# A change to a kernel

A Trainium2 kernel in Tile. Each change is traced through the code before it is run; then its result is given, and at the end why.

## The inputs

From the reference program:

~~~python
D_MODEL = 1024
BATCH = 1
SEQ = 256
DEPTH = 2
PLE_DIM = 256
MIX_WIDTH = D_MODEL
RET_HEAD_DIM = 128
RET_HEADS = (MIX_WIDTH // 2) // RET_HEAD_DIM
RET_WIDTH = RET_HEADS * RET_HEAD_DIM
MOBA_HEAD_DIM = 128
MOBA_HEADS = (MIX_WIDTH - RET_WIDTH) // MOBA_HEAD_DIM
MOBA_WIDTH = MOBA_HEADS * MOBA_HEAD_DIM
SPLIT_SIZES = [RET_WIDTH] * 4 + [MOBA_WIDTH] * 4
IN_WIDTH = sum(SPLIT_SIZES)
RET_CHUNK = 128
MOBA_BLOCK = 256
MOBA_TOPK = 3
MOBA_Q_CHUNK = 64
N_BUCKETS = 32
MAX_DISTANCE = 2048
ROPE_THETA = 10000.0
EPS = 1e-6
NEG_INF = -1e30
kernel_name = "hymba_retention_moba_hybrid"
_drawn_inputs = setup_inputs
def setup_inputs(seed: int = 0) -> dict:
    key = jax.random.key(seed)
    ks = jax.random.split(key, 12)
    f = jnp.float32
    nrm = jax.random.normal
    return {
        "x": nrm(ks[0], (BATCH, SEQ, D_MODEL), f),
        "p": nrm(ks[1], (DEPTH, BATCH, SEQ, PLE_DIM), f),
        "norm_g": 1.0 + 0.02 * nrm(ks[2], (DEPTH, D_MODEL), f),
        "w_in": nrm(ks[3], (DEPTH, D_MODEL, IN_WIDTH), f) * D_MODEL ** -0.5,
        "ret_norm_g": 1.0 + 0.02 * nrm(ks[4], (DEPTH, RET_WIDTH), f),
        "q_norm_g": 1.0 + 0.02 * nrm(ks[5], (DEPTH, MOBA_HEAD_DIM), f),
        "k_norm_g": 1.0 + 0.02 * nrm(ks[6], (DEPTH, MOBA_HEAD_DIM), f),
        "rel_bias": 0.5 * nrm(ks[7], (N_BUCKETS, MOBA_HEADS), f),
        "w_out": nrm(ks[8], (DEPTH, MIX_WIDTH, D_MODEL), f) * MIX_WIDTH ** -0.5,
        "w_ple": nrm(ks[9], (DEPTH, PLE_DIM, D_MODEL), f) * PLE_DIM ** -0.5,
        "ple_norm_g": 1.0 + 0.02 * nrm(ks[10], (DEPTH, D_MODEL), f),
        "w_ple_gate": nrm(ks[11], (DEPTH, D_MODEL, D_MODEL), f) * D_MODEL ** -0.5,
    }
def setup_inputs(seed=0):
    import zlib
    import numpy as np
    out = dict(_drawn_inputs(seed))
    spreads = {}
    factors = {'ret_norm_g': 5.927,
     'q_norm_g': 8.0,
     'k_norm_g': 8.0,
     'ple_norm_g': 4.621,
     'rel_bias': 5.015}
    for name, (base, spread) in spreads.items():
        noise = np.random.default_rng([zlib.crc32(name.encode()), seed]).standard_normal(out[name].shape)
        drawn = base * np.exp(spread * noise) if base else spread * noise
        out[name] = __import__('jax').numpy.asarray(drawn.astype(out[name].dtype))
    for name, factor in factors.items():
        out[name] = (out[name] * factor).astype(out[name].dtype)
    return out
~~~

## The kernel

This version passes the check below. Parts that the changes do not touch are left out, as marked.

~~~python
import collections
import math
from contextlib import ExitStack
import numpy as np
import concourse.bass as bass
import concourse.tile as tile
from concourse import mybir
from concourse._compat import with_exitstack
F32 = mybir.dt.float32
F32R = mybir.dt.float32r
U16 = mybir.dt.uint16
AF = mybir.ActivationFunctionType
ALU = mybir.AluOpType
AX = mybir.AxisListType
P = 128
D = 1024
S = 256
MT = S // P
KT = D // P
DEPTH = 2
H = 4
DH = 128
GW = 512
PLE = 256
N_BUCKETS = 32
MAX_DISTANCE = 2048
ROPE_THETA = 10000.0
EPS = 1e-6
NEG_INF = -1e30
RQ, RK, RV, RZ, MQ, MK, MV, MZ = range(8)
ORDER = (MQ, MK, RQ, RK, MZ, MV, RV, RZ)
WARM = 9
SPAN = 384
C_ROT = 0
C_DEC = MT * 2 * DH
C_END = C_DEC + H * 256
BLOCK = GW + S
Q_NG = 0
Q_RG = Q_NG + DEPTH * KT
Q_QG = Q_RG + DEPTH * H
Q_KG = Q_QG + DEPTH
Q_END = Q_KG + DEPTH
FIRST = 2 * S + Q_END
EARLY = {0: FIRST, "late": S, ("K", 0): GW, 1: BLOCK, ("K", 1): GW, **{k: BLOCK for k in range(2, KT)}}
PE, ACT, DVE, POOL, SP = range(5)
ROW = 0.227
LANES, LINE = 4, 4
TILE = 12 * ROW
HOP = 0.15
TURN = 0
AHEAD = 1.6
U_BUFS, W_BUFS, T_BUFS = 3, 2, 3
BUFS = dict(T=T_BUFS, V=1, G=1, PS=1)
S_BUFS, H_BUFS = 8, 5
LIFT = {("gen", 38): 4.0, ("rope", 3): -7.0, ("gen", 4): -4.0, ("gate", 1): 1.0, ("hr1", 3): 2.0}
class Chain:
    count = collections.Counter()
    def __init__(self, gen, key, at):
        self.gen, self.key, self.ready, self.done, self.on = gen, key, at, False, None
        self.name = gen.__name__, Chain.count[gen.__name__]
        Chain.count[gen.__name__] += 1
        self.next()
    def due(self):
        return (self.key() if callable(self.key) else self.key) + LIFT.get(self.name, 0.0)
    def next(self):
        try:
            self.want = next(self.gen)
        except StopIteration:
            self.want, self.done = None, True
class Mark:
    done, ready = False, 0.0
class Flow:
    def __init__(self, slots):
        self.clock = {PE: 0.0, ACT: 3.0, DVE: 1.0, POOL: 1.0, SP: 0.7}
        self.dma = 0.0
        self.live = []
        self.free_at = {k: [0.0] * n for k, n in slots.items()}
        self.lent, self.lending = [], False
        self.loaded, self.after_turn = 0.0, False
        self.end = 0.0
    def begin(self, gen, key, at=None):
        c = Chain(gen, key, self.clock[PE] + HOP if at is None else at)
        if not c.done:
            self.live.append(c)
        return c
    def reach(self, mark):
        mark.done, mark.ready = True, self.end
    def soon(self, slack):
        return self.clock[PE] + slack
    def can(self, c):
        eng, cost, take, after, mb = c.want
        r = c.ready if c.on in (None, eng) else c.ready + HOP
        for w in after:
            if not w.done:
                return None
            r = max(r, w.ready + HOP)
        for s in take:
            if not self.free_at[s]:
                return None
            r = max(r, min(self.free_at[s]))
        if mb is None:
            return r
        r = max(r, self.dma - self.backlog())
        if mb and callable(c.key) and r < c.due():
            for o in self.live:
                if o.want[0] == SP and o.want[4] == TURN:
                    t = self.can(o)
                    if t is not None and t < r + AHEAD:
                        r = max(r, t + 1.3)
        return r
    def backlog(self):
        return 9.0 if self.dma < 14 else 1.6 if self.dma < 60 else 0.7
    def pick(self):
        by = {}
# ... lines 115 to 119 left out
        for eng, cs in by.items():
            start = max(self.clock[eng], min(r for r, _ in cs))
            if best is None or start < best[0]:
                best = start, eng, cs
# ... lines 124 to 127 left out
    def lay(self, start, c):
        eng, cost, take, after, mb = c.want
# ... lines 130 to 140 left out
        c.ready, c.on = self.end, eng
        if mb is not None:
# ... lines 143 to 145 left out
            self.after_turn = not mb
            self.dma = max(self.dma, start + (1.3 if mb else 1.0)) + (rate * mb if mb else 1.4)
            c.ready = self.dma + (0.9 if mb else 0.65)
            if mb:
                self.loaded = start
            else:
                c.ready += 0.75 * max(0.0, self.loaded + 2.6 - start)
        c.next()
        if c.done:
            self.live.remove(c)
    def free(self, name, at=None):
        self.free_at[name].append(self.end if at is None else at)
    def lend(self, *names):
        t = self.end + 1e-6 * len(self.lent)
        for n in names:
            t = max(t, min(self.free_at[n]))
            self.free_at[n].remove(min(self.free_at[n]))
        self.back(names, t)
    def back(self, names, at):
        if names is None:
            self.free("w", at)
        elif self.lending:
            at += 1e-7
            self.free("w", at)
            self.lent.append((at, names))
        else:
            for n in names:
                self.free(n, at)
    def run(self):
        while (p := self.pick()) is not None and p[0] <= self.clock[PE]:
            self.lay(*p)
    def row(self, us):
        self.run()
        self.clock[PE] += us
    def force(self):
        p = self.pick()
        assert p is not None, [c.want for c in self.live]
        self.lay(*p)
    def need(self, c):
        while not c.done:
            self.force()
        self.clock[PE] = max(self.clock[PE], c.ready + HOP)
    def take(self, name):
        while not self.free_at[name]:
            self.force()
        t = min(self.free_at[name])
        self.free_at[name].remove(t)
        self.clock[PE] = max(self.clock[PE], t)
    def drain(self):
        while self.live:
            self.force()
def ask(eng, cost, take=(), after=(), mb=None):
    return eng, cost, take, after, mb
@with_exitstack
def tile_hybrid_trunk(ctx: ExitStack, tc: tile.TileContext, early, x, pT, ple_g, rel_bias,
                      w_in, w_out, w_ple, w_gate, consts, out):
    nc = tc.nc
    E_ = mybir.EngineType
    ctx.enter_context(tc.manual_schedule(engines={E_.PE, E_.SP, E_.Activation, E_.DVE, E_.Pool}))
    def pool(name, bufs, space=None):
        kw = {} if space is None else {"space": space}
        return ctx.enter_context(tc.tile_pool(name=name, bufs=bufs, **kw))
    Chain.count.clear()
    flow = Flow(dict(wst=S_BUFS, w=H_BUFS, tmp=4, tok=3, u16=U_BUFS, w16=W_BUFS, T=T_BUFS, PS=1, V=1, G=1, K2=1, Q2=1, acc=4, mix=4))
    cp = pool("cp", 1)
    cq = pool("cq", 1)
    wst_p = pool("wst", S_BUFS)
    wh_p = pool("wh", H_BUFS)
    wl_p = pool("wl", H_BUFS)
    cr = pool("cr", 1)
    act_p = pool("act", 2)
    cs = pool("cs", 1)
    ct = pool("ct", 1)
    xp = pool("xp", 1)
    big = pool("big", T_BUFS)
    tmp_p = pool("tmp", 4)
    tok_p = pool("tok", 3)
    sm = pool("sm", 4)
    acc_p = pool("acc", 4, bass.MemoryType.PSUM)
    mix_p = pool("mix", 4, bass.MemoryType.PSUM)
    dram = pool("dram", 1, bass.MemoryType.DRAM)
    def small(n, name):
        return sm.tile([P, n], F32, name=name)
    par = cp.tile([P, Q_END], F32, name="par")
    warm = small(1, "warm")
    nc.vector.memset(warm, 0.0)
    nc.scalar.activation(warm, warm, AF.Tanh)
    ones = nc.const_aps.tensor(1.0, (P, GW), mybir.dt.bfloat16)
    ps0 = mix_p.tile([P, GW], F32, name="mix")
    for i in range(WARM):
        nc.tensor.matmul(ps0, ones[:, :P], ones, start=True, stop=True)
    flow.clock[PE] = 4.3
    x_t = xp.tile([P, MT, D], F32, name="x_t")
    cst = cp.tile([P, C_END], F32, name="cst")
    neghalf = cq.tile([P, 8], F32, name="neghalf")
    nc.vector.memset(neghalf, -0.5)
    rb = cr.tile([H, N_BUCKETS], F32, name="rb")
    cq.tile([P, 16], F32, name="gap")
    cs.tile([P, 48], F32, name="gap")
    ct.tile([P, 48], F32, name="gap")
    nc.scalar.dma_start(rb, rel_bias)
    qkg = cq.tile([P, DEPTH], F32, name="qkg")
    rot = cst[:, C_ROT:C_DEC].rearrange("p (m t d) -> p m t d", m=MT, t=2)
    dec = cst[:, C_DEC:C_END].rearrange("p (h n) -> p h n", h=H)
    tbias = cp.tile([P, H, S], F32, name="tb")
    def load(dst, src, mb, after=()):
        def gen():
            yield ask(SP, 0.45, after=after, mb=mb)
            nc.sync.dma_start(dst(), src())
            yield ask(SP, 0.0)
        return gen()
    class Stage:
        all, skip = [], 0
        def __init__(self, src):
            self.names = [None, None]
            self.i = len(Stage.all)
            Stage.all.append(self)
            self.parts = [None, None]
            self.chains = [None, None]
            self.src = src
            self.lead = [9.3] * 2
            if src is not None:
                for c in range(self.skip, 2):
                    self.chains[c] = flow.begin(self.gen(c), lambda c=c: due(2 * self.i + c) - self.lead[c], 0.0)
        def gen(self, c):
            yield ask(SP, 0.42, take=("wst",), mb=0.5)
            s = wst_p.tile([P, 2, GW], F32, name="wst")
            nc.sync.dma_start(s, self.src[:, 2 * c:2 * c + 2])
            self.lead[c] = 9.6
            yield ask(ACT, 0.955, take=("w",))
            self.names[c] = names = flow.got
            if names == ("K2",):
                both = big.tile([P, 2, 2, GW], F32R, name="K2", bufs=1)
                hi, lo = both[:, 0], both[:, 1]
            else:
                hi, lo = (big.tile([P, 2, GW], F32R, name=n, bufs=BUFS[n]) for n in names) if names else (
                    wh_p.tile([P, 2, GW], F32R, name="wh"), wl_p.tile([P, 2, GW], F32R, name="wl"))
            nc.scalar.copy(hi, s)
            self.lead[c] = 5.7
            yield ask(DVE, 1.135)
            nc.vector.tensor_tensor(lo, s, hi.bitcast(F32), op=ALU.subtract)
            self.parts[c] = [(hi[:, k], lo[:, k]) for k in range(2)]
            flow.free("wst")
        def part(self, c):
            now[0] = max(now[0], 2 * self.i + c)
            flow.need(self.chains[c])
            return self.parts[c]
        def free(self, c):
            flow.back(self.names[c], flow.clock[PE])
    now = [0]
    def due(i):
        return flow.clock[PE] + (i - now[0]) * TILE
    class Parts:
        def __init__(self):
            self.both = act_p.tile([P, KT, 2, S], F32R, name="a")
            self.hi, self.lo = self.both[:, :, 0], self.both[:, :, 1]
            self.made = {}
        def of(self, m, k):
            return (v[:, k, m * P:(m + 1) * P] for v in (self.hi, self.lo))
        def need(self, m, k):
            if (m, k) in self.made:
                flow.need(self.made.pop((m, k)))
    def columns(w, sl):
        t0, t1 = sl.start // P, sl.stop // P
        return bass.AP(tensor=w.tensor, offset=w.offset + (LANES - 1 - t0) * LINE,
                       ap=[w.ap[0], [-LINE, t1 - t0], [LANES * LINE, P // LINE], [1, LINE]])
    def lanes(w):
        return columns(w, slice(0, GW))
    def line_half(w, c0):
        return bass.AP(tensor=w.tensor, offset=w.offset + c0 + (LANES - 1) * LINE,
                       ap=[w.ap[0], [-LINE, LANES], [LANES * LINE, S // LANES // LINE], [1, LINE]])
    def mm3(ps, a, m, k, stage, kk, start, stop, cols=slice(0, GW)):
        a.need(m, k)
        wh, wl = stage.part(kk // 2)[kk % 2]
        ah, al = a.of(m, k)
        flow.row(3 * ROW * (cols.stop - cols.start) / GW)
        wh, wl = (lanes(w) if cols.stop - cols.start == GW else line_half(w, cols.start) for w in (wh, wl))
        nc.tensor.matmul(ps, ah, wh, start=start, stop=False)
        nc.tensor.matmul(ps, ah, wl, start=False, stop=False)
        nc.tensor.matmul(ps, al, wh, start=False, stop=stop)
    def bank(pool, name):
        flow.take(name)
        return pool.tile([P, GW], F32, name=name)
    groups = []
    def tick():
        while groups:
            conds, fn, banks, margin = groups[0]
            cs = [c for f in conds for c in f()]
            if any(c is None for c in cs) or not all(c.done and c.ready + margin <= flow.clock[PE] for c in cs):
                return
            if sum(t + (0 if conds else margin) <= flow.clock[PE] for t in flow.free_at["mix"]) < banks:
                return
            groups.pop(0)
            fn()
    def force_groups():
        while groups:
            conds, fn, *_ = groups.pop(0)
            for f in conds:
                for c in f():
                    flow.need(c)
            fn()
    a0 = Parts()
    gains = {}
    def early_block(key):
        at = sum(EARLY[k] for k in list(EARLY)[:list(EARLY).index(key)])
        return early[:, at:at + EARLY[key]]
    def first_block(k, home, at):
        b = home[:, at:at + BLOCK]
        w = b[:, :GW] if k else home[:, at:at + 2 * FIRST].rearrange("p (t n) -> p t n", t=2)[:, :, :S].rearrange("p t (l n) -> p t l n", n=2 * LINE)
        src = b[:, GW:] if k else home[:, at + S:at + 2 * S]
        n = BLOCK if k else FIRST
        yield ask(SP, 0.43, mb=n / 2048)
        nc.sync.dma_start(home[:, at:at + n], early_block(k))
        yield ask(ACT, 0.62 if k else 0.36, take=() if k % 2 else ("w",))
        if k == 0:
            gains["g"] = home[:, at + 2 * S:at + FIRST]
            nc.gpsimd.tensor_copy(par, gains["g"])
        if k % 2 == 0:
            firsts["w"] = wh_p.tile([P, 2, GW], F32R, name="wh"), wl_p.tile([P, 2, GW], F32R, name="wl")
        hi, lo = firsts[k, "w"] = [v[:, k % 2] for v in firsts["w"]]
        if k:
            nc.scalar.copy(hi, w)
            firsts[k, "lo"] = flow.begin(first_low(k, w, hi, lo), k - 19.7, flow.end + HOP)
        else:
            firsts["split"] = [v.rearrange("p (l t n) -> p t l n", t=2, n=2 * LINE) for v in (hi, lo)]
            nc.scalar.copy(firsts["split"][0][:, 0], w[:, 0])
        g = gains["g"][:, Q_NG + k:Q_NG + k + 1]
        if k < 3:
            yield ask(DVE, 0.35)
            nc.vector.tensor_scalar(a0.hi[:, k], src, g, None, op0=ALU.mult)
        else:
            yield ask(ACT, 0.45)
            nc.scalar.activation(a0.hi[:, k], src, AF.Copy, scale=g)
        firsts[k, "a"] = flow.begin(first_input(k, src, g), k - (19.6 if k else 19.9), flow.end)
    def late_columns(home):
        w = home[:, :2 * FIRST].rearrange("p (t n) -> p t n", t=2)[:, :, :S]
        yield ask(SP, 0.43, mb=S / 2048)
        nc.sync.dma_start(w[:, 1], early_block("late"))
        w = w.rearrange("p t (l n) -> p t l n", n=2 * LINE)
        yield ask(ACT, 0.36)
        hi, lo = firsts["split"]
        nc.scalar.copy(hi[:, 1], w[:, 1])
        firsts[0, "lo"] = flow.begin(first_low(0, w, hi, lo), -19.7, flow.end + HOP)
    def key_block(k):
        yield ask(SP, 0.43, take=() if k else ("wst",), mb=0.25)
        if not k:
            firsts["K"] = wst_p.tile([P, 2, GW], F32, name="wst")
        src = firsts["K"][:, k]
        nc.sync.dma_start(src, early_block(("K", k)))
        yield ask(ACT, 0.62 if k else 0.36, take=() if k else ("w",))
        if not k:
            firsts["Kw"] = wh_p.tile([P, 2, GW], F32R, name="wh"), wl_p.tile([P, 2, GW], F32R, name="wl")
        hi, lo = firsts["K", k, "w"] = [v[:, k] for v in firsts["Kw"]]
        if k:
            nc.scalar.copy(hi, src)
            firsts["K", k, "lo"] = flow.begin(key_low(k, src, hi, lo), k - 19.3, flow.end + HOP)
        else:
            firsts["K", k, "half"] = flow.begin(key_half(src, hi, lo), -19.65, flow.end - 0.36)
            nc.scalar.copy(hi[:, :S], src[:, :S])
    def key_half(src, hi, lo):
        yield ask(DVE, 0.35)
        nc.vector.tensor_copy(hi[:, S:], src[:, S:])
        firsts["K", 0, "lo"] = flow.begin(key_low(0, src, hi, lo), -19.6, flow.end + HOP)
    def key_low(k, src, hi, lo):
        yield ask(DVE, 0.605)
        nc.vector.tensor_tensor(lo, src, hi.bitcast(F32), op=ALU.subtract)
        if k:
            flow.free("wst")
    def first_done(k):
        firsts["left", k] = firsts.get(("left", k), 2) - 1
        if k >= 4 and not firsts["left", k]:
            flow.free("wst")
    def first_low(k, w, hi, lo):
        yield ask(DVE, 0.605)
        nc.vector.tensor_tensor(lo, w, hi.bitcast(F32), op=ALU.subtract)
        first_done(k)
    def first_input(k, src, g):
        yield ask(DVE, 0.4)
        nc.vector.scalar_tensor_tensor(a0.lo[:, k], src, g, a0.hi[:, k].bitcast(F32),
                                       op0=ALU.mult, op1=ALU.subtract)
        first_done(k)
    firsts = {}
    class FirstStage(Stage):
        def __init__(self, src, skip):
            self.skip = skip
            super().__init__(src)
    def first_rows(k, ps, start, stop, key=()):
        now[0] = max(now[0], k // 2 + (k > 1))
        flow.need(firsts[key + (k,)])
        wh, wl = firsts[key + (k, "w")]
        if key + (k, "half") in firsts:
            flow.need(firsts[key + (k, "half")])
        rows = [(("lo", "hi"), wh, (k, "a")), (("hi", "lo"), wl, key + (k, "lo"))]
        order = [(("hi", "hi"), wh, None)] + (rows if k == 0 or key else rows[::-1])
        for i, (which, w, c) in enumerate(order):
# ... lines 441 to 443 left out
            for j, sl in enumerate([slice(S, GW), slice(0, S)] if halves else [slice(0, GW)]):
                if j:
                    flow.need(firsts["late"])
                for m in range(MT):
                    flow.row(0.12 if halves else ROW)
                    nc.tensor.matmul(ps[m][:, sl], (a0.lo if which[0] == "lo" else a0.hi)[:, k, m * P:(m + 1) * P],
                                     columns(w, sl), start=start and i + j == 0, stop=stop and i == 2)
    def first_blocks():
        home, at = act_p.tile([P, KT, 2, S], F32, name="a").rearrange("p k t s -> p (k t s)"), 0
        for k in range(KT):
            if k >= 4:
                flow.take("wst")
                home, at = wst_p.tile([P, 2, GW], F32, name="wst").rearrange("p k n -> p (k n)"), 0
            firsts[k,] = flow.begin(first_block(k, home, at), k - 20.0, 0.0)
            if k == 0:
                firsts["late"] = flow.begin(late_columns(home), -19.95, 0.0)
            if k < 2:
                firsts["K", k] = flow.begin(key_block(k), k - 19.5, 0.0)
            at += BLOCK if k else 2 * FIRST
    first_blocks()
    S_IN, S_OUT, S_PLE, S_GATE = {}, {}, {}, {}
    PF, PH, GB = {}, {}, {}
# ... lines 466 to 479 left out
    L_X = flow.begin(load(lambda: x_t, lambda: x, 1.0), 20.2, 0.0)
    bd = dram.tile([H, SPAN], F32, name="bd")
    bt = tbias.rearrange("p h s -> p (h s)")[:H, :SPAN]
    def bias():
        yield ask(POOL, 0.5)
# ... lines 485 to 487 left out
        nc.gpsimd.tensor_copy(bt[:, P - 1:P - 1 + exact], rb[:, :exact])
        for b in range(exact, max(runs) + 1):
            i, n = runs.index(b), runs.count(b)
            nc.gpsimd.tensor_copy(bt[:, P - 1 + i:P - 1 + i + n], rb[:, b:b + 1].to_broadcast([H, n]))
# ... lines 492 to 496 left out
        shifts = bass.AP(tensor=bd.tensor, offset=bd.offset, ap=[[1, P], [SPAN, H], [1, S]])
        nc.sync.dma_start(tbias, shifts)
        yield ask(SP, 0.0)
    L_B = flow.begin(bias(), 44.7, 3.0)
    L_ROT = flow.begin(load(lambda: cst[:, :C_DEC], lambda: consts[:, :C_DEC], 0.25), 22.9, 0.0)
    L_DEC = flow.begin(load(lambda: cst[:, C_DEC:], lambda: consts[:, C_DEC:], 0.5), 75.0, 60.0)
    def halves(src, name):
        yield ask(ACT, 0.95, take=("u16",))
        u = tok_p.tile([P, 2, GW], U16, name="u16", bufs=U_BUFS)
        nc.scalar.copy(u, src.bitcast(U16).rearrange("p (n t) -> p t n", t=2))
        if name:
            flow.free(name)
        return u
    def turned(u, raw, take=()):
        yield ask(SP, 1.25, take=("w16",), mb=TURN)
        w = tok_p.tile([P, 2, 4, P], U16, name="w16", bufs=W_BUFS)
        nc.sync.dma_start(w.rearrange("p t h k -> p (t h) k"), u.rearrange("p t n -> p (t n)"),
                          transpose=True)
        dst = None
        for t in range(2):
            yield ask(DVE, 0.35, take=() if t else take)
            if not t:
                flow.free("u16")
                dst = raw()
            v = dst[:, t]
            nc.vector.tensor_copy(v, w[:, t].rearrange("p (h b) k -> p h (b k)", h=v.shape[1]))
        flow.free("w16")
    def to_parts(a, m, k0, u, g=None):
        box = []
        def raw():
            box.append(tmp_p.tile([P, GW], F32, name="tmp"))
            return box[0].bitcast(U16).rearrange("p (j k t) -> p t j k", j=4, t=2)
        yield from turned(u, raw, ("tmp",))
        src = box[0].rearrange("p (k t) -> p k t", k=4)
        if g is not None:
            yield ask(DVE, 0.605)
            nc.vector.tensor_tensor(src, src, g[:, :, None].to_broadcast([P, 4, P]), op=ALU.mult)
        yield ask(ACT, 0.53)
        h = a.hi[:, k0:k0 + 4, m * P:(m + 1) * P]
        nc.scalar.copy(h, src)
        yield ask(DVE, 0.605)
        nc.vector.tensor_tensor(a.lo[:, k0:k0 + 4, m * P:(m + 1) * P], src, h.bitcast(F32), op=ALU.subtract)
        flow.free("tmp")
    def made(a, m, k0, c):
        for k in range(k0, k0 + 4):
            a.made[m, k] = c
        return c
    def rsqrt(dst, src, scale, us):
        n = src.shape[-1]
        t = small(8, "rs_t")
        yield ask(DVE, 0.1)
        nc.vector.tensor_scalar(t[:, :n], src, scale, EPS, op0=ALU.mult, op1=ALU.add)
        yield ask(POOL, us)
        nc.gpsimd.tensor_tensor(dst, t[:, :n], neghalf[:, :n], op=ALU.pow)
    def squares(srcs, t, bank=None):
        for j, s in enumerate(srcs):
            yield ask(ACT, 0.62, take=("tmp",))
            junk = tmp_p.tile([P, GW], F32, name="tmp")
            nc.scalar.activation(junk, s, AF.Square, accum_out=t[:, j:j + 1])
            flow.free("tmp")
    def summed(t):
        r = small(1, "ssq1")
        yield ask(DVE, 0.1)
        nc.vector.tensor_tensor(r, t[:, 0:1], t[:, 1:2], op=ALU.add)
        return r
    E, ST_X = {}, {}
    DONE = [[[Mark() for _ in range(2)] for _ in range(MT)] for _ in range(DEPTH)]
    def x_stats(l, m, after=()):
        t = small(2, "ssq")
        yield ask(ACT, 0.0, after=after)
        yield from squares([x_t[:, m, :GW], x_t[:, m, GW:]], t)
        ss = yield from summed(t)
        e = small(1, "epsx")
        yield ask(DVE, 0.1)
        nc.vector.tensor_scalar(e, ss, EPS / D, EPS * EPS, op0=ALU.mult, op1=ALU.add)
        ST_X[l, m, "e"] = e
        ST_X[l, m] = flow.begin(x_scale(l, m, ss), flow.soon(4 if l else 0.3), flow.end)
    def x_scale(l, m, ss):
        r, h, r2 = (small(1, n) for n in ("rstd", "hr", "rstd2"))
        yield from rsqrt(r, ss, 1.0 / D, 0.55)
        yield ask(DVE, 0.1)
        nc.vector.tensor_scalar(h, r, 0.5, None, op0=ALU.mult)
        yield ask(DVE, 0.1)
        nc.vector.tensor_tensor(r2, r, r, op=ALU.mult)
        ST_X[l, m, "v"] = r, h, r2
    def embed(l):
# ... lines 583 to 585 left out
        E[l] = xp.tile([P, MT, D], F32, name="E")
        w = S_PLE[l]
        def scaled(m, ps):
            t = small(2, "ssq")
            yield from squares(ps, t)
            s = yield from summed(t)
            r, h = small(1, "er"), small(1, "her")
            yield from rsqrt(r, s, 1.0 / D, 0.55)
            yield ask(DVE, 0.1)
            nc.vector.tensor_scalar(h, r, 0.5, None, op0=ALU.mult)
            for n in range(2):
                sl = slice(n * GW, (n + 1) * GW)
                yield ask(DVE, 0.665, after=(L_GB[l],))
                nc.vector.scalar_tensor_tensor(E[l][:, m, sl], ps[n], h, gb[:, sl],
                                               op0=ALU.mult, op1=ALU.mult)
                flow.free("mix")
        for m in range(MT):
# ... lines 603 to 614 left out
    L_PF, L_GB = {}, {}
    def load_p(l):
        if not l:
            PF["all"] = cp.tile([P, DEPTH, 2, S], F32, name="pf")
            L_PF["all"] = flow.begin(load(lambda: PF["all"], lambda: pT, 0.5), flow.soon(20))
        PF[l], L_PF[l] = PF["all"][:, l], L_PF["all"]
        GB[l] = cp.tile([P, D], F32, name="gb")
        L_GB[l] = flow.begin(load(lambda: GB[l], lambda: ple_g[l][None, :].to_broadcast([P, D]), 0.5),
                             flow.soon(25))
        ph = cp.tile([P, 2, S], F32R, name="ph")
        pl = cp.tile([P, 2, S], F32R, name="pl")
        def split():
            yield ask(ACT, 0.53, after=(L_PF[l],))
            nc.scalar.copy(ph, PF[l])
            yield ask(DVE, 0.605)
            nc.vector.tensor_tensor(pl, PF[l], ph.bitcast(F32), op=ALU.subtract)
        PH[l] = ph, pl, flow.begin(split(), flow.soon(60))
    def layer(l, aT):
        last = l == DEPTH - 1
        T, TC, V, G, VC, GC = {}, {}, {}, {}, {}, {}
        K2, Q2 = {}, {}
        VA = {g: Mark() for g in (MV, RV)}
        def stats(m):
            return ST_X[l, m, "v"]
        def need_stats(m):
            return (ST_X[l, m],)
        def to_heads(name, m, u, scale=None):
            def raw():
                if name not in T:
                    T[name] = big.tile([P, H, S], F32, name="T")
                return T[name].bitcast(U16).rearrange("p h (k t) -> p t h k", t=2)[:, :, :, m * P:(m + 1) * P]
            yield from turned(u, raw, () if m else ("T",))
            t = slice(m * P, (m + 1) * P)
            src = T[name][:, :, t]
# ... lines 649 to 651 left out
                nc.scalar.activation(src, src, AF.Copy, scale=scale)
            elif name in (MK, RQ):
                yield ask(ACT, 0.53, take=() if m else ("K2",))
                if not m:
                    K2[name] = big.tile([P, 2, H, S], F32R, name="K2", bufs=1)
                hi, lo = (K2[name][:, i, :, t] for i in range(2))
                nc.scalar.copy(hi, src)
                yield ask(DVE, 0.605)
                nc.vector.tensor_tensor(lo, src, hi.bitcast(F32), op=ALU.subtract)
            elif (name, m) in ((MQ, 1), (RK, 0)):
                yield ask(ACT, 0.64, take=("Q2",))
                both = cs.tile([P, 2, H, P], F32R, name="Q2")
                hi, lo = Q2[name] = both[:, 0], both[:, 1]
                if scale is None:
                    nc.scalar.copy(hi, src)
                else:
                    nc.scalar.activation(hi, src, AF.Copy, scale=scale)
                yield ask(DVE, 0.605)
                if scale is None:
                    nc.vector.tensor_tensor(lo, src, hi.bitcast(F32), op=ALU.subtract)
                else:
                    nc.vector.scalar_tensor_tensor(lo, src, scale, hi.bitcast(F32), op0=ALU.mult, op1=ALU.subtract)
        def qk_norm(g, m, ps):
            ss = small(H, "qss")
            yield ask(ACT, 0.255, take=("tmp",))
            junk = tmp_p.tile([P, GW], F32, name="tmp")
            for h in range(H):
                if h:
                    yield ask(ACT, 0.255)
                sl = slice(h * DH, (h + 1) * DH)
                nc.scalar.activation(junk[:, sl], ps[:, sl], AF.Square, accum_out=ss[:, h:h + 1])
            flow.free("tmp")
            t, r = small(H, "qms"), small(H, "qr")
            yield ask(DVE, 0.14, after=(ST_X[l, m, 0],))
            nc.vector.tensor_scalar(t, ss, 1.0 / DH, ST_X[l, m, "e"], op0=ALU.mult, op1=ALU.add)
            yield ask(POOL, 1.0)
            nc.gpsimd.tensor_tensor(r, t, neghalf[:, :H], op=ALU.pow)
            yield ask(DVE, 0.605, take=("tok",))
            o = tok_p.tile([P, GW], F32, name="tok")
            nc.vector.tensor_tensor(o.rearrange("p (h d) -> p h d", h=H), ps.rearrange("p (h d) -> p h d", h=H),
                                    r[:, :, None].to_broadcast([P, H, DH]), op=ALU.mult)
            flow.free("acc")
            u = yield from halves(o, "tok")
            yield from to_heads(g, m, u, qkg[:, l:l + 1] if g == MQ else None)
        def rope(g, m, ps):
            src = ps.rearrange("p (h a d) -> p h a d", h=H, a=2)
            cos, sin = (rot[:, m, j].rearrange("p (a d) -> p a d", a=2)[:, None].to_broadcast([P, H, 2, DH // 2])
                        for j in range(2))
            yield ask(DVE, 0.605, take=("tmp", "tok"), after=(L_ROT,))
            t = tmp_p.tile([P, GW], F32, name="tmp")
            o = tok_p.tile([P, GW], F32, name="tok")
            tv, ov = (v.rearrange("p (h a d) -> p h a d", h=H, a=2) for v in (t, o))
            nc.vector.tensor_tensor(tv, src, cos, op=ALU.mult)
            yield ask(DVE, 0.605)
            nc.vector.tensor_tensor(ov, src[:, :, ::-1], sin, op=ALU.mult)
            flow.free("acc" if l or g == RK else "mix")
            TC[g, m].key += 20.1
            yield ask(DVE, 0.605)
            nc.vector.tensor_tensor(o, o, t, op=ALU.add)
            flow.free("tmp")
            u = yield from halves(o, "tok")
            yield from to_heads(g, m, u)
        def value(g, m, ps):
            yield ask(ACT, 0.585, take=() if m else ("V",), after=need_stats(m) + ((VA[g],) if m else ()))
            if not m:
                V[g] = big.tile([P, MT, GW], F32, name="V", bufs=1)
                flow.reach(VA[g])
            nc.scalar.activation(V[g][:, m], ps, AF.Copy, scale=stats(m)[0 if g == MV else 2])
            flow.free("acc")
        def gate(g, m, ps):
            yield ask(ACT, 0.59, take=("tmp",), after=need_stats(m))
            th = tmp_p.tile([P, GW], F32, name="tmp")
            nc.scalar.activation(th, ps, AF.Tanh, scale=stats(m)[1])
            yield ask(DVE, 0.605, take=() if m else ("G",))
            if not m:
                G[g] = big.tile([P, MT, GW], F32, name="G", bufs=1)
            nc.vector.scalar_tensor_tensor(G[g][:, m], th, 1.0, ps, op0=ALU.add, op1=ALU.mult)
            flow.free("acc")
            flow.free("tmp")
        def after_proj(g, m, ps):
            fn, slack = {MQ: (qk_norm, -1.0 if l else -5.8), MK: (qk_norm, -4.1 if l else 1.1), RQ: (rope, 8.2),
                         RK: (rope, 0), MZ: (gate, 2.6), MV: (value, 3.2), RV: (value, -4.2), RZ: (ret_gate, -6.2)}[g]
            c = flow.begin(fn(g, m, ps), flow.soon(slack))
            {MV: VC, RV: VC, MZ: GC, RZ: GC}.get(g, TC)[g, m] = c
            if g == RZ:
                YC[m, 0] = made(yT, m, 0, c)
        def project(gs, by_m=False, pre=None):
            ps = pre or {}
            for half in range(2):
                rows = [(k, g, m) for g in gs for k in range(2 if pre and not half else 0, 4) for m in range(MT)]
                if len(gs) > 1 or half and by_m:
                    rows.sort(key=lambda r: r[2])
                for i, (k, g, m) in enumerate(rows):
                    st = S_IN[l, g, half]
                    if half + k == 0:
                        ps[g, m] = bank(acc_p, "acc") if l or g != RQ else bank(mix_p, "mix")
                    mm3(ps[g, m], aT, m, half * 4 + k, st, k, half + k == 0, half == 1 and k == 3)
                    if m and k % 2:
                        st.free(k // 2)
                    if half and k == 3:
                        after_proj(g, m, ps[g, m])
                    if i % 2:
                        tick()
        DEN, PC, box = {}, {}, {}
        def probs(m, h0, per, ps):
            n = (m + 1) * P
            psv = ps.rearrange("p (h t) -> p h t", h=per)
            yield ask(DVE, 0.6, take=("tok",))
            s = tok_p.tile([P, GW], F32, name="tok")
            sv = s.rearrange("p (h t) -> p h t", h=per)
            nc.vector.tensor_tensor(sv, psv, tbias[:, h0:h0 + per, n - 1::-1], op=ALU.add)
            flow.free("mix")
            nm = small(H, "nm")
            yield ask(DVE, 0.6)
            nc.vector.tensor_reduce(nm[:, :per], sv, axis=AX.X, op=ALU.max, negate=True)
            for j in range(per):
                yield ask(ACT, 0.39 if per == 4 else 0.5)
                nc.scalar.activation(sv[:, j], sv[:, j], AF.Exp, bias=nm[:, j:j + 1],
                                     accum_out=DEN[m][:, h0 + j:h0 + j + 1])
            u = yield from halves(s, "tok")
            raw = box["PT"].bitcast(U16).rearrange("p h (k t) -> p t h k", t=2)
            yield from turned(u, lambda: raw[:, :, h0:h0 + per, m * P:m * P + n])
        def three(ps, w, x):
            for i, (a, b) in enumerate(((0, 0), (0, 1), (1, 0))):
                nc.tensor.matmul(ps, w[a], x[b], start=i == 0, stop=i == 2)
        def moba_scores():
            q, k = T[MQ], T[MK]
            flow.take("PS")
            box["PT"] = big.tile([P, H, S + P], F32, name="PS", bufs=1)
            for m in range(MT):
                DEN[m] = small(H, "den")
            for m, h0, per in ((0, 0, 4), (1, 0, 2), (1, 2, 2)):
                n = (m + 1) * P
                ps = bank(mix_p, "mix")
                psv = ps.rearrange("p (h t) -> p h t", h=per)
                for h in range(h0, h0 + per):
                    if m:
                        flow.row(0.342)
                        three(psv[:, h - h0], [v[:, h] for v in Q2[MQ]], [K2[MK][:, i, h] for i in range(2)])
                    else:
                        flow.row(0.22)
                        nc.tensor.matmul(psv[:, h], q[:, h, :P], k[:, h, :P], start=True, stop=True)
                PC[m, h0] = flow.begin(probs(m, h0, per, ps), flow.soon(-1.4))
            for n in ("T", "T", "K2", "Q2"):
                flow.free(n, flow.clock[PE])
        def pv(m, lhs, v):
            ps = bank(mix_p, "mix")
            for h in range(H):
                for b in range(m + 1):
                    flow.row(0.22)
                    nc.tensor.matmul(ps[:, h * DH:(h + 1) * DH], lhs(h, m, b),
                                     v[:, b, h * DH:(h + 1) * DH], start=b == 0, stop=b == m)
            return ps
        yT, YC = Parts(), {}
        def moba_y(m, ps):
            ri = small(H, "ri")
            yield ask(DVE, 0.1)
            nc.vector.reciprocal(ri, DEN[m])
            yield ask(DVE, 0.14)
            nc.vector.tensor_scalar(ri, ri, stats(m)[1], None, op0=ALU.mult)
            yield ask(DVE, 0.26, take=("tok",), after=(GC[MZ, m],))
            y = tok_p.tile([P, GW], F32, name="tok")
            for h in range(H):
                if h:
                    yield ask(DVE, 0.26)
                sl = slice(h * DH, (h + 1) * DH)
                nc.vector.scalar_tensor_tensor(y[:, sl], ps[:, sl], ri[:, h:h + 1], G[MZ][:, m, sl],
                                               op0=ALU.mult, op1=ALU.mult)
            flow.free("mix")
            if m:
                flow.free("G")
            u = yield from halves(y, "tok")
            yield from to_parts(yT, m, 4, u)
        def moba_out():
            for m in range(MT):
                ps = pv(m, lambda h, m, b: box["PT"][:, h, (m + b) * P:(m + b + 1) * P], V[MV])
                YC[m, 4] = made(yT, m, 4, flow.begin(moba_y(m, ps), flow.soon(3.1)))
            flow.free("PS", flow.clock[PE])
            flow.free("V", flow.clock[PE])
            ret_scores_own()
        SC, RO, RC = {}, {}, {}
        def decayed(h0, n, cols, ps):
            yield ask(DVE, 0.605, after=(L_DEC,))
            nc.vector.tensor_tensor(box["ST"][:, h0:h0 + n, cols], ps.rearrange("p (h t) -> p h t", h=n),
                                    dec[:, h0:h0 + n, :GW // n], op=ALU.mult)
            flow.free("mix")
        def ret_scores_own():
            q, k = T[RQ], T[RK]
            flow.take("PS")
            box["ST"] = big.tile([P, H, S + P], F32, name="PS", bufs=1)
            ps = bank(mix_p, "mix")
            for h in range(H):
                flow.row(0.22)
                nc.tensor.matmul(ps[:, h * P:(h + 1) * P], k[:, h, P:], q[:, h, P:], start=True, stop=True)
            SC["own"] = flow.begin(decayed(0, H, slice(S, S + P), ps), flow.soon(4.9))
            for n in ("T", "T"):
                flow.free(n, flow.clock[PE])
        def ret_scores():
            for h0 in range(0, H, 2):
                ps = bank(mix_p, "mix")
                for h in range(h0, h0 + 2):
                    flow.row(0.342)
                    three(ps[:, (h - h0) * S:(h - h0 + 1) * S], [v[:, h] for v in Q2[RK]],
                          [K2[RQ][:, i, h] for i in range(2)])
                SC[h0] = flow.begin(decayed(h0, 2, slice(0, S), ps), flow.soon(4.2))
            for n in ("K2", "Q2"):
                flow.free(n, flow.clock[PE])
        def ret_norm(m, ps):
            st = sm.tile([P, H, 6], F32, name="bst")
            mv = sm.tile([P, H, 2], F32, name="bmv")
            for h in range(H):
                yield ask(DVE, 0.2)
                nc.vector.bn_stats(st[:, h], ps[:, h * DH:(h + 1) * DH])
            for h in range(H):
                yield ask(DVE, 0.07)
                nc.vector.bn_aggr(mv[:, h], st[:, h])
            r, r2 = small(H, "ro"), small(H, "ro2")
            yield from rsqrt(r, mv[:, :, 1], stats(m)[2], 1.0)
            yield ask(DVE, 0.14)
            nc.vector.tensor_scalar(r2, r, stats(m)[2], 0.5, op0=ALU.mult, op1=ALU.mult)
            mr = small(H, "mr")
            yield ask(DVE, 0.15)
            nc.vector.scalar_tensor_tensor(mr, mv[:, :, 0], -1.0, r2, op0=ALU.mult, op1=ALU.mult)
            for h in range(H):
                sl = slice(h * DH, (h + 1) * DH)
                yield ask(ACT, 0.19, take=() if m or h else ("T",))
                if "all" not in RO:
                    RO["all"] = big.tile([P, H, S], F32, name="T").rearrange("p h s -> p (h s)")
# ... lines 880 to 883 left out
        def ret_out():
            for m in range(MT):
                ps = pv(m, lambda h, m, b: box["ST"][:, h, S:] if b else box["ST"][:, h, m * P:(m + 1) * P], V[RV])
                RC[m] = flow.begin(ret_norm(m, ps), flow.soon(9.6))
            flow.free("PS", flow.clock[PE])
            flow.free("V", flow.clock[PE])
            flow.lending = True
            flow.lend("T", "T")
            flow.lend("V", "PS")
            flow.lend("K2")
        def ret_tanh(m, ps, mark):
            yield ask(ACT, 0.59, take=("tmp",), after=need_stats(m))
            mark.tile = tmp_p.tile([P, GW], F32, name="tmp")
            nc.scalar.activation(mark.tile, ps, AF.Tanh, scale=stats(m)[1])
            flow.reach(mark)
        def ret_gate(g, m, ps):
# ... lines 900 to 904 left out
            y = tok_p.tile([P, GW], F32, name="tok")
            nc.vector.tensor_tensor(y, RO[m], ps, op=ALU.mult)
            if m:
                flow.free("T")
                flow.lend("T", "G")
            yield ask(DVE, 0.605, after=(th,))
            nc.vector.scalar_tensor_tensor(y, th.tile, 1.0, y, op0=ALU.add, op1=ALU.mult)
            flow.free("acc")
            flow.free("tmp")
            u = yield from halves(y, "tok")
            yield from to_parts(yT, m, 0, u, par[:, Q_RG + l * H:Q_RG + (l + 1) * H])
        def both(d, *keys):
            return lambda: [d.get((g, m)) for g in keys for m in range(MT)]
# ... lines 918 to 924 left out
        if l == 0:
# ... lines 926 to 934 left out
            for m in range(MT):
                after_proj(MQ, m, ps[m])
            nc.gpsimd.tensor_scalar(qkg, par[:, Q_QG:Q_QG + DEPTH], DH ** -0.5, None, op0=ALU.mult)
            nc.gpsimd.tensor_tensor(qkg, qkg, par[:, Q_KG:Q_KG + DEPTH], op=ALU.mult)
            project((MK,), pre={(MK, m): pk[m] for m in range(MT)})
        else:
# ... lines 941 to 957 left out
        SQ = [small(2, "sq") for _ in range(MT)]
        def added(m, n, ps):
            xs = x_t[:, m, n * GW:(n + 1) * GW]
            yield ask(DVE, 0.605)
            nc.vector.tensor_tensor(xs, ps, xs, op=ALU.add)
            flow.free("acc")
            u = yield from halves(xs, None)
            flow.begin(squared(m, n, xs), flow.soon(3 + 2 * m), flow.end)
            yield from to_parts(x1T, m, n * 4, u)
        def squared(m, n, xs):
            yield from squares([xs], SQ[m][:, n:n + 1])
            flow.reach(SQD[m][n])
        SQD = [[Mark() for _ in range(2)] for _ in range(MT)]
        HR = {}
        def hr1(m):
            s = small(1, "ssq1")
            yield ask(DVE, 0.15, after=SQD[m])
            nc.vector.tensor_tensor(s, SQ[m][:, 0:1], SQ[m][:, 1:2], op=ALU.add)
            r, h = small(1, "r1"), small(1, "hr1")
            yield from rsqrt(r, s, 1.0 / D, 0.55)
            yield ask(DVE, 0.1)
            nc.vector.tensor_scalar(h, r, 0.5, None, op0=ALU.mult)
            HR[m, "v"] = h
        for m in range(MT):
# ... lines 982 to 992 left out
        def gated(ps, m, c0, width, n):
# ... lines 994 to 996 left out
            th = tmp_p.tile([P, GW], F32, name="tmp")[:, :width]
# ... lines 998 to 1003 left out
            yield ask(DVE, 0.06 + 0.55 * f, after=(ST_X[l, m, "E"],))
            nc.vector.scalar_tensor_tensor(th, th, 1.0, E[l][:, m, sl], op0=ALU.add, op1=ALU.mult)
            yield ask(DVE, 0.06 + 0.55 * f)
            nc.vector.tensor_tensor(x_t[:, m, sl], x_t[:, m, sl], th, op=ALU.add)
            flow.free("tmp")
            flow.reach(DONE[l][m][n])
# ... lines 1010 to 1056 left out
def _bucket(dist):
    exact = N_BUCKETS // 2
    if dist < exact:
        return dist
    return min(exact + int(math.log(dist / exact) / math.log(MAX_DISTANCE / exact) * (N_BUCKETS - exact)),
               N_BUCKETS - 1)
def kernel(**inputs):
# ... lines 1064 to 1068 left out
    def laned(w, runs=P // LINE):
        return w.reshape(*w.shape[:-1], -1, LANES, runs, LINE)[..., ::-1, :, :].swapaxes(-3, -2).reshape(w.shape)
    def rows(w, n, half, runs=P // LINE):
        L, K, N = w.shape
        t = laned(w, runs).reshape(L, half, K // P // half, P, N // n, n)
        return np.ascontiguousarray(t.transpose(0, 4, 1, 3, 2, 5))
    def cols(g):
        return g.reshape(-1, P).T
# ... lines 1077 to 1103 left out
    for name, v in arrays.items():
        v = np.ascontiguousarray(v)
        maps[f"in_{name}"] = v
        args.append(nc.dram_tensor(f"in_{name}", v.shape, mybir.dt.from_np(v.dtype), kind="ExternalInput").ap())
    args.append(nc.dram_tensor("out_0", (S, D), F32, kind="ExternalOutput").ap())
    with tile.TileContext(nc, schedule_with_timeline_sim=True) as tc:
        tile_hybrid_trunk(tc, *args)
    r = run(nc, [maps], core_ids=[0])
    return r.results[0]["out_0"].reshape(1, S, D)
~~~

## The check

Each version is built for the chip and then run in the instruction-level simulator with its race detector on. The run must end, and the outputs must be finite and agree with the reference within bounds. A version can fail by a data race, a semaphore race, a deadlock, NaN or inf, wrong values, a read of memory that it has not written, or a refusal by the build. The simulator fills memory that was never written with NaN and refuses most reads of bytes that still belong to an earlier tile. Tile gives a tile its slot at its first write; tiles of one tag take their slots in the order in which the code first writes them, while other ready work may be reordered; a deadlock over slots is found when the kernel is built.

## Change 1, to the kernel above

~~~diff
--- before.py
+++ after.py
@@ -284,7 +284,8 @@
             self.lead[c] = 5.7
             yield ask(DVE, 1.135)
             nc.vector.tensor_tensor(lo, s, hi.bitcast(F32), op=ALU.subtract)
-            self.parts[c] = [(hi[:, k], lo[:, k]) for k in range(2)]
+            raw = s.bitcast(F32R)
+            self.parts[c] = [(raw[:, k], lo[:, k]) for k in range(2)]
             flow.free("wst")
         def part(self, c):
             now[0] = max(now[0], 2 * self.i + c)
~~~

### Trace

1. The diff has one hunk, in `Stage.gen`.
 - `raw = s.bitcast(F32R)` is a view of the `wst` staging tile, `[P, 2, GW]` F32, tag `wst`, pool `bufs=S_BUFS` = 8.
 - `self.parts[c]` now holds `raw[:, k]` where it held `hi[:, k]`. `lo[:, k]` stays. No semaphore, PSUM bank or shape changes.

2. Who reads the new operand? `mm3` does `wh, wl = stage.part(kk // 2)[kk % 2]`, then `matmul(ps, ah, wh)`, `matmul(ps, ah, wl)` and `matmul(ps, al, wh)`. Two of the three matmuls now read `s`. Its bytes come from `nc.sync.dma_start(s, ...)` before `part()` returns, so they are written. `raw[:, k]` has 512 contiguous elements, as `hi[:, k]` had, so the pattern from `lanes` stays inside the row: the highest lane starts at 12, and 12+31·16+3 = 511.

3. Is the value right? `lo = s - hi`, where `hi` is the F32R-rounded copy. If the PE reduces raw fp32 exactly as the ACT copy does, the sum is unchanged. If it uses more bits, `ah*lo` is partly counted twice. The Trainium skill does not say how the PE rounds float32r, nor whether an operand written by a DMA is accepted as float32r. This stays open as a risk of F or H.

4. Lifetime of `s`. Before the change its last accessor was the DVE `tensor_tensor(lo, s, ...)`, and `flow.free("wst")` right after it matched that. Now the last accessors are the PE matmuls, emitted later, when `mm3` gets to this half. The `flow.free("wst")` line is unmoved, so the planner believes the slot is free after the subtract.

5. Can the bytes be overwritten beneath the matmuls? Tile's release depends on every accessor of the tile, so the write into the reused slot waits for those matmuls. A silent overwrite is therefore not the expected form. The question becomes whether the emitted order can meet that wait.

6. How far ahead do loads run? The planner has 8 `wst` counts and 5 `w` counts. A half leaves `wst` once it is converted into a `w` pair, and the pair goes back only at `st.free(k // 2)`, after the matmuls. With five halves N..N+4 converted and unread, the planner has returned five `wst` counts, so it can emit the DMAs of N+5..N+12. The tile of N+8 reuses the slot of N. Its DMA is then emitted on SP before the matmuls of N are emitted on PE.

7. Does that state occur? `due()` acts as an ordering key; in `can` a load's ready time comes from slots, DMA backlog and nearby TURN requests. All of a stage's chains begin in its constructor at time 0.0. Tile consumption is 12*0.227 = 2.72 us per half, against ACT 0.955 and DVE 1.135 us for a conversion. During attention (`moba_scores`, `moba_out`, `ret_scores`, `ret_out`) PE consumes no weight half, while `flow.row` keeps advancing the clock and `run` keeps placing loads. `flow.lend("T", "T")`, `("V", "PS")` and `("K2")` add further `w` credit, making more than five converted halves possible. The selection lines in `pick` are partly left out, so the exact index is not computed here.

8. Does waiting on SP close a cycle? The kernel runs under `manual_schedule` with SP and PE among the engines, so each keeps the emitted order. Take N as the first half of the output projection, converted ahead of attention. The DMA of N+8 on SP waits for the matmuls of N. Those need `yT`, through `a.need(m, k)`, made by `to_parts` → `turned`, whose `nc.sync.dma_start(..., transpose=True)` is also on SP. PE also has earlier scores and `pv` matmuls to issue, fed by the transposes of `to_heads` and `probs`. Any such transpose emitted behind the DMA of N+8 gives: SP load waits PE matmul N; PE matmul N waits the transpose; the transpose sits behind the load. Nothing breaks the ring.

9. Would a shallower lookahead escape? That requires each N+8 load to come after all transposes feeding matmul N. Both layers have long stretches of transposes with no weight half consumed, and loads are favoured whenever a count is free. The old guard was precisely that `wst` ended at the subtract; now the staging ring of 8 must cover converted and unconverted halves together, while the planner allows 13 or more.

10. Other places: `hi` is still written and still read by the subtract, so `w`, `K2` and lent tiles release properly. `FirstStage` uses the same `gen` for its remaining halves. `first_blocks` and `key_block` share the `wst` ring, and their accessors are unchanged.

11. Weighing: the slot cycle is met when the build places tiles, before any value is compared. A rounding difference or a float32r operand refusal is possible but rests on unseen behaviour. The forecast is a deadlock over `wst` slots between SP loads and PE matmuls.

Verdict before the run: it deadlocks (chance of passing: 7 in 100).

### Result

The version deadlocked.

~~~text
DeadlockException: Deadlock detected!
Tile wst_2696 (needed by I-2697, InstDMACopy from kernel.py::273) is waiting for a slot of tag 'wst' (without tag= or offset=, a tile's tag is its name) of pool 'wst' (bufs=8); all of that tag's slots are held by wst_2520, wst_2535, wst_2553, wst_2572, wst_2583, wst_2604, wst_2645, wst_2679.
If the tiles on a line above must be live at the same time, raise bufs= for their tag or give some of them another tag.
  line 1110, in kernel: with tile.TileContext(nc, schedule_with_timeline_sim=True) as tc:
~~~

## Trying a fix

Steps 4, 6 and 8 already found this fault. The message has `wst_2696` waiting at I-2697, the load of line 273, while eight tiles from `wst_2520` to `wst_2679` hold the `bufs=8` slots. The repair must return the `wst` count where the matmuls are finished, in `Stage.free`, instead of after the subtract.

~~~diff
--- before.py
+++ after.py
@@ -287,5 +287,4 @@
             raw = s.bitcast(F32R)
             self.parts[c] = [(raw[:, k], lo[:, k]) for k in range(2)]
-            flow.free("wst")
         def part(self, c):
             now[0] = max(now[0], 2 * self.i + c)
@@ -294,4 +293,6 @@
         def free(self, c):
             flow.back(self.names[c], flow.clock[PE])
+            if self.parts[c]:
+                flow.free("wst", flow.clock[PE])
     now = [0]
     def due(i):
~~~

A load into a reused `wst` slot is now emitted only after the matmuls that release it, so the SP wait points backwards. The eight counts must cover every half held at once; the left-out output and gate loops may need more, which would trip the assertion in `force`. The deadlock also hid the question of step 3: the DMA-written bytes read as float32r may be refused, or be rounded otherwise than `hi`. That second risk is heavy. Chance of passing: 40 in 100.

The patched version was refused by the build.

~~~text
DOES NOT COMPILE: [INTERNAL_ERROR] [NCC_INLA001] Unhandled exception with message: === BIR verification failed ===
Reason: Instruction output is consumed by FP32r matmult I-308 but is not rounded to FP32r
Instruction: I-187
Opcode: DMACopy
Instruction Source: (DMACopy: I-187)Source Kernel "kernel:"File "kernel.py",line 273
Output index: 0
Argument AP:
Access Pattern: [[1024,128],[1,1024]]
Offset: 0
Memory Location: {wst_186}@SB<0,39296>(128x4096)#Internal DebugInfo: <wst_186||[128, 2, 512]>
[cut]
~~~

### A second try, on top of the first

The run shows the slot deadlock gone and the fault it hid in view. The build names `DMACopy` I-187, line 273, writing `wst_186`, `[128, 2, 512]`, whose output FP32r matmult I-308 consumes unrounded. The rest of the message is cut. Line 273 is the load in `Stage.gen`; the change's `raw = s.bitcast(F32R)` relabels those bytes and rounds nothing. `mm3` hands them to two float32r matmuls. This repair reads staging as what it holds, F32, in `mm3`. An F32 product of `ah` with `s = hi + lo` already contains `ah*lo`, so the `wl` matmul must go; `ah*s + al*s` is the whole product. Left-out lines in `embed` likely unpack `part()` for float32r matmuls, so `parts` must carry the rounded `hi` again, and the raw view travels beside it.

~~~diff
--- before.py
+++ after.py
@@ -263,4 +263,5 @@
             self.parts = [None, None]
             self.chains = [None, None]
+            self.raw = [None, None]
             self.src = src
             self.lead = [9.3] * 2
@@ -285,6 +286,6 @@
             yield ask(DVE, 1.135)
             nc.vector.tensor_tensor(lo, s, hi.bitcast(F32), op=ALU.subtract)
-            raw = s.bitcast(F32R)
-            self.parts[c] = [(raw[:, k], lo[:, k]) for k in range(2)]
+            self.raw[c] = [s[:, k] for k in range(2)]
+            self.parts[c] = [(hi[:, k], lo[:, k]) for k in range(2)]
         def part(self, c):
             now[0] = max(now[0], 2 * self.i + c)
@@ -319,11 +320,11 @@
     def mm3(ps, a, m, k, stage, kk, start, stop, cols=slice(0, GW)):
         a.need(m, k)
-        wh, wl = stage.part(kk // 2)[kk % 2]
-        ah, al = a.of(m, k)
+        stage.part(kk // 2)
+        w = stage.raw[kk // 2][kk % 2]
+        ah, al = (v.bitcast(F32) for v in a.of(m, k))
         flow.row(3 * ROW * (cols.stop - cols.start) / GW)
-        wh, wl = (lanes(w) if cols.stop - cols.start == GW else line_half(w, cols.start) for w in (wh, wl))
-        nc.tensor.matmul(ps, ah, wh, start=start, stop=False)
-        nc.tensor.matmul(ps, ah, wl, start=False, stop=False)
-        nc.tensor.matmul(ps, al, wh, start=False, stop=stop)
+        w = lanes(w) if cols.stop - cols.start == GW else line_half(w, cols.start)
+        nc.tensor.matmul(ps, ah, w, start=start, stop=False)
+        nc.tensor.matmul(ps, al, w, start=False, stop=stop)
     def bank(pool, name):
         flow.take(name)
~~~

No float32r matmul at a printed line reads DMA-written bytes now, so the named refusal should not recur. The F32 matmuls keep reading `wst`, and the count still returns in `Stage.free`. Two risks are new: for `MK` in layer 0, float32r matmuls from `first_rows` and F32 ones may share an accumulation group, and left-out lines may use the stages in a way not visible here. The kernel already runs F32 matmuls in its scores, which weighs towards passing. Chance of passing: 72 in 100.

The patched version passed the check.

The patch cures the fault for the check: no slot deadlock or float32r refusal remains, though the patched version was not run on a chip. `mm3` keeps the raw read but drops the float32r view and one matmul. At its calls the converted pair is unread after the subtract, yet holds its `w` count until `Stage.free`. That `embed` needs `hi` was a guess at left-out lines, and no run tested it.

## Why change 1 failed

The rule is that Tile releases a slot only after every accessor of its tile. A hand-kept count that returns before the last of them is emitted lets the planner emit a load that waits for work not yet emitted. Under `manual_schedule` each queue keeps the emitted order, so such a load holds back what is queued behind it on SP, and it deadlocks where the work that it waits for needs something held back. Before the change the subtract was the last reader of `s`, which matched `flow.free("wst")`; the matmuls read `hi` in its own slot, returned by `st.free`.

The runs showed a second fault. In this kernel a float32r matmul needs an operand whose producer rounded it to float32r. That rule comes from the build's message: a bitcast changes only the label, and the producer stays the DMA. Before the change `nc.scalar.copy(hi, s)` wrote the F32R tile and so did the rounding.

On a chip. The build stops while the instructions are being ordered, so no program exists and nothing reaches a chip.

The trace in hindsight. Steps 4 to 6 decided the first failure and hold: the last accessor moved to PE while the planner's free stayed, and 5 + 8 = 13 against 8 slots recounts correctly.

Step 9 is false in "loads are favoured whenever a count is free". `can` bounds a load by `self.dma - self.backlog()` and, when a transpose is near, delays it with `r = max(r, t + 1.3)`. Its "long stretches of transposes with no weight half consumed" was not shown either: `tick()` also runs groups inside `project`, and the lines that fill `groups` are left out.

Step 8's choice of N as the first output-projection half was a guess. The message names the waiting load and the eight holders, but neither that half nor the transpose that would close the ring, so that part of the ring is inferred.

Step 3 asked whether an operand written by a DMA is accepted as float32r. The first try's run answers it for this F32 load read through a bitcast: the build refuses. Step 11 was right to expect the deadlock first, but the refusal stood behind it, so mending the slots alone could not pass. How the PE would have rounded the raw bytes stays open, since no such version ran; the patched version multiplies them as F32.

To carry over. When a consumer is switched from a converted copy to its staging tile, find the tile's new last reader and compare it with the hand-kept free. Then count the tiles the planner allows live against `bufs` when the issuing queue keeps emitted order. Ask also what the conversion supplied: a bitcast to float32r does not replace a producer that rounds.
